# A change to a kernel

A Trainium2 kernel in Tile. Each change is traced through the code before it is run; then its result is given, and at the end why.

## The inputs

From the reference program:

~~~python
D_MODEL = 1024
BATCH = 1
SEQ = 256
DEPTH = 2
CTX_LEN = 256
GRID_W = 64
NORM_EPS = 1e-6
LRU_WIDTH = D_MODEL
LRU_BLOCKS = 16
LRU_BLOCK_W = LRU_WIDTH // LRU_BLOCKS
CONV_WIDTH = 4
RGLRU_C = 8.0
GLA_HEADS = 4
GLA_DK = D_MODEL // 2 // GLA_HEADS
GLA_DV = D_MODEL // GLA_HEADS
GLA_GATE_RANK = 16
GLA_TAU = 16.0
GLA_CHUNK = 64
ATT_HEADS = 8
ATT_KV_HEADS = 2
ATT_GROUP = ATT_HEADS // ATT_KV_HEADS
HEAD_DIM = 128
Q_BLOCK = 128
ROPE_THETA = 10000.0
ROPE_AXIS_DIM = HEAD_DIM // 2
D_FF = 4 * D_MODEL
N_BRANCHES = 3
BRANCH_WIDTH = D_MODEL
PROJ_WIDTHS = (LRU_WIDTH, LRU_WIDTH,
               GLA_HEADS * GLA_DK, GLA_HEADS * GLA_DK, GLA_HEADS * GLA_DV, GLA_HEADS * GLA_DV, 2 * GLA_GATE_RANK,
               ATT_HEADS * HEAD_DIM, ATT_KV_HEADS * HEAD_DIM, ATT_KV_HEADS * HEAD_DIM,
               N_BRANCHES * D_MODEL)
PROJ_SPLITS = tuple(sum(PROJ_WIDTHS[:i + 1]) for i in range(len(PROJ_WIDTHS) - 1))
D_PROJ = sum(PROJ_WIDTHS)
~~~

The reference program's inputs, by name, type and shape:

~~~text
x: float32 [1, 256, 1024]
c: float32 [1, 1024]
ctx: float32 [1, 256, 1024]
c_ctx: float32 [1024]
mod_w: float32 [2, 1024, 6144]
mod_b: float32 [2, 6144]
norm1_g: float32 [2, 1024]
norm2_g: float32 [2, 1024]
w_in: float32 [2, 1024, 9760]
conv_w: float32 [2, 4, 1024]
conv_b: float32 [2, 1024]
lru_a_w: float32 [2, 2, 16, 64, 64]
lru_a_b: float32 [2, 2, 1024]
lru_x_w: float32 [2, 2, 16, 64, 64]
lru_x_b: float32 [2, 2, 1024]
lru_lambda: float32 [2, 2, 1024]
gla_gate_w: float32 [2, 2, 16, 512]
gla_gate_b: float32 [2, 2, 512]
gla_norm_g: float32 [2, 256]
q_norm_g: float32 [2, 128]
k_norm_g: float32 [2, 128]
w_branch: float32 [2, 3, 1024, 1024]
w_out: float32 [2, 1024, 1024]
mlp_w1: float32 [2, 1024, 4096]
mlp_w2: float32 [2, 4096, 1024]
~~~

## The kernel

This version passes the check below. Parts that the changes do not touch are left out, as marked.

~~~python
from contextlib import ExitStack, nullcontext
import concourse.bass as bass
import concourse.tile as tile
from concourse import mybir
from concourse._compat import with_exitstack
F32 = mybir.dt.float32
F32R = mybir.dt.float32r
U32 = mybir.dt.uint32
AF = mybir.ActivationFunctionType
ALU = mybir.AluOpType
PSUM = bass.MemoryType.PSUM
D = 1024
KT = 8
T = 512
EPS = 1e-6
# ... lines 16 to 22 stand in the diff
E_KC, E_QC, E_O, E_NEW, E_DEC, E_K, E_V, E_KT, E_PT, E_XP = "V", "S", "S", "S", "G", "S", "S", "V", "V", "S"
# ... lines 24 to 32 stand in the diff
O_AQ, O_AK, O_AV, O_BG = 5152, 6176, 6432, 6688
PCOLS = {}
_n = 0
for _name, _w in (("n1", 8), ("n2", 8), ("modb", 48), ("cw", 32), ("cb", 8), ("ab", 16), ("xb", 16),
                  ("lam", 16), ("gb", 8), ("gng", 2), ("qg", 1), ("kg", 1)):
    PCOLS[_name] = (_n, _n + _w)
    _n += _w
NPAR = _n
def weight_order(l):
    o = []
    o += [("in", O_LY + 128 * i) for i in range(8)]
    o += [("in", O_LX + 128 * i) for i in range(8)]
    def head(h):
        return ([("in", O_GK + 128 * h), ("in", O_GQ + 128 * h)]
                + [("tok", O_GV + 256 * h, j) for j in range(2)]
                + [("in", O_GR + 256 * h), ("in", O_GR + 256 * h + 128)])
    def merge(b, i):
        return [("br", b, i), ("in", O_BG + 1024 * b + 128 * i)]
    for h in range(2):
        o += head(h)
    for i in range(4):
        o += merge(0, i)
# ... lines 55 to 77 left out
def trunk_kernel(ctx: ExitStack, tc: tile.TileContext, out: bass.AP, d: dict):
    nc = tc.nc
    V, S, G, P = nc.vector, nc.scalar, nc.gpsimd, nc.tensor
    const = ctx.enter_context(tc.tile_pool(name="const", bufs=1))
    wraw = ctx.enter_context(tc.tile_pool(name="wraw", bufs=WRB))
    wsp = ctx.enter_context(tc.tile_pool(name="wsp", bufs=WSPB))
    hp = ctx.enter_context(tc.tile_pool(name="hp", bufs=1))
    yp = ctx.enter_context(tc.tile_pool(name="yp", bufs=2))
    bigp = ctx.enter_context(tc.tile_pool(name="bigp", bufs=1))
    lp = ctx.enter_context(tc.tile_pool(name="lp", bufs=1))
    t2 = ctx.enter_context(tc.tile_pool(name="t2", bufs=NT2))
    t1 = ctx.enter_context(tc.tile_pool(name="t1", bufs=NT1))
    g2 = ctx.enter_context(tc.tile_pool(name="g2", bufs=G2B))
    sm = ctx.enter_context(tc.tile_pool(name="sm", bufs=2))
    ps_mm = ctx.enter_context(tc.tile_pool(name="ps_mm", bufs=PMM, space=PSUM))
    ps_mx = ctx.enter_context(tc.tile_pool(name="ps_mx", bufs=8 - PMM, space=PSUM))
    def tmp():
        return t2.tile([128, 512], F32, name="t2")
    def gtmp():
        return g2.tile([128, 512], F32, name="g2")
    def tmp1(dt=F32, shape=(128, 256)):
        return t1.tile(list(shape), dt, name="t1")
    def rsqrt(dst, src, scale, eps):
        n = src.shape[-1]
        V.tensor_scalar(dst, src, scale, eps, op0=ALU.mult, op1=ALU.add)
        G.tensor_tensor(dst, dst, mhalf[:, :n], op=ALU.pow)
    def cp(e):
        return {"V": V.tensor_copy, "S": S.copy, "G": G.tensor_copy}[e]
    def mx():
        return ps_mx.tile([128, 512], F32, name="mx")
    ident = const.tile([128, 128], F32, name="ident")
# ... lines 109 to 111 left out
    cs = const.tile([128, KT, 32], F32, name="cs")
    ones = const.tile([128, 128], F32, name="ones")
    meanc = const.tile([128, 1], F32, name="meanc")
    epsc = const.tile([128, 1], F32, name="epsc")
# ... lines 116 to 124 left out
    pick = const.tile([128, 2, 32], F32, name="pick")
# ... lines 126 to 128 left out
    def pc(l, name, a=0, n=None):
        lo, hi = PCOLS[name]
        return par[:, l, lo + a:hi if n is None else lo + a + n]
    th = const.tile([128, KT, 2], F32, name="th")
    S.activation(th, c8, AF.Tanh, scale=0.5)
    V.scalar_tensor_tensor(th, th, 1.0, c8, op0=ALU.add, op1=ALU.mult)
    V.tensor_scalar(cs[:, :, 0:2], th, 0.5, None, op0=ALU.mult)
    def load_x():
        x = bigp.tile([128, KT, T], F32, name="big")
        for k in range(0, KT, 2):
            nc.sync.dma_start(x[:, k:k + 2, :], d["xt"][:, k:k + 2, :])
        return x
    x1 = load_x()
    nc.sync.dma_start(par, d["par"])
    order = {(l,) + w: i for i, (l, w) in enumerate((l, w) for l in range(NL) for w in weight_order(l))}
    def weight(*key, hi=None, lo=None, ahead=AHEAD):
        with tc.high_priority(ahead):
            r = wraw.tile([128, 1024], F32, name="wraw")
            nc.sync.dma_start(r, d["wt"][order[key]])
            wh = wsp.tile([128, 1024], F32R, name="wh")
            wl = wsp.tile([128, 1024], F32R, name="wl")
            if hi == "V":
                V.tensor_copy(wh, r)
            else:
# ... lines 153 to 176 stand in the diff
        V.tensor_tensor(lo, src, hi.bitcast(F32), op=ALU.subtract)
    modT = [lp.tile([128, 48, 2], F32, name=f"modT{l}") for l in range(NL)]
    def mod_cols(l, n, terms, nk, dsts):
        ps = mx()
# ... lines 181 to 206 stand in the diff
                        S.activation(a, t, AF.Copy, scale=c)
                    elif b:
                        V.scalar_tensor_tensor(a, t, c, a, op0=ALU.mult, op1=ALU.add)
# ... lines 210 to 219 stand in the diff
        if u < 2:
            nc.sync.dma_start(t, src.rearrange("p k (h c) -> p k h c", h=2)[:, :, :, 256 * h:256 * h + 256])
        else:
            nc.sync.dma_start(t.rearrange("p k h c -> p k (h c)"), src[:, :, 512 * h:512 * h + 512])
# ... lines 224 to 230 stand in the diff
        acc = tmp()
        S.activation(acc[:, :n], x[:, 0, c0:c1], AF.Square)
        for k in range(1, KT):
            sq = tmp()
            S.activation(sq[:, :n], x[:, k, c0:c1], AF.Square)
            V.tensor_tensor(acc[:, :n], acc[:, :n], sq[:, :n], op=ALU.add)
        ps = mx()
        for t in range(nt):
            P.matmul(ps[:, t:t + 1], acc[:, 128 * t:128 * t + 128], meanc, start=True, stop=True)
        rs = sm.tile([128, 4], F32, name="rs")
        rsqrt(rs[:, :nt], ps[:, :nt], 1.0 / D, EPS)
        pb = mx()
        for t in range(nt):
            dg = tmp1()
            V.tensor_scalar(dg[:, :128], ident, rs[:, t:t + 1], None, op0=ALU.mult)
            P.matmul(pb[:, 128 * t:128 * t + 128], ones, dg[:, :128], start=True, stop=True)
        sb = tmp()
        S.copy(sb[:, :n], pb[:, :n])
        return pb, sb
    def norm_mul(l, which):
        a = sm.tile([128, 8, 2], F32, name="amul")
        g = pc(l, "n1" if which == 1 else "n2").unsqueeze(2).to_broadcast([128, 8, 2])
        return (hp.tile([128, KT, T], F32R, name="hh"), hp.tile([128, KT, T], F32R, name="hl"), a, g)
    def norm_apply(l, which, x, c0, c1, st, hn, ks):
        n = c1 - c0
        sh0, sc0 = (0, 8) if which == 1 else (24, 32)
        hh, hl, a, g = hn
# ... lines 258 to 278 left out
    st = norm_stats(x1, 0)
# ... lines 280 to 290 left out
    S.activation(la, la, AF.Exp, scale=-1.0)
    V.tensor_scalar(lb, la, 2.0, None, op0=ALU.add)
    V.reciprocal(lb, lb)
    V.tensor_tensor(la, la, lb, op=ALU.mult)
    V.tensor_tensor(lb, la, la, op=ALU.mult)
    V.tensor_scalar(lc, lb, 1.0 / 17, 1.0 / 15, op0=ALU.mult, op1=ALU.add)
    for n in (13, 11, 9, 7, 5, 3, 1):
        V.tensor_tensor(lc, lc, lb, op=ALU.mult)
        V.tensor_scalar(lc, lc, 1.0 / n, None, op0=ALU.add)
    V.tensor_tensor(lc, lc, la, op=ALU.mult)
    V.tensor_scalar(lam, lam, -1.0, 0.0, op0=ALU.mult, op1=ALU.max)
    V.scalar_tensor_tensor(lam, lc, 2.0, lam, op0=ALU.mult, op1=ALU.add)
# ... lines 303 to 305 left out
    lo_, _ = PCOLS["ab"]
    _, hi_ = PCOLS["xb"]
    V.tensor_scalar(habx, par[:, :, lo_:hi_], 0.5, None, op0=ALU.mult)
    for l in range(NL):
        last = l == NL - 1
        c0 = 256 if last else 0
        n0 = T - c0
        x = x1
        hh, hl = hn1[:2]
        if l == 0:
            nc.sync.dma_start(masks, d["masks"])
            nc.sync.dma_start(rmask, d["rmask"])
        def ytiles(tag):
            if last:
                y = yp.tile([128, KT, T], F32R, name="yp", tag=tag)
                return Tokens(y, 0), Tokens(y, 256)
            return (Tokens(yp.tile([128, KT, T], F32R, name="yh"), 0), Tokens(yp.tile([128, KT, T], F32R, name="yl"), 0))
        y1h, y1l = ytiles("yh")
        ge = {}
        ws_ = [yp.tile([128, 4, 2, T], F32, name="lru", tag=t) for t in ("yh", "yl")]
        ws_.append((yp if last else bigp).tile([128, 4, 2, T], F32, name="lru", tag="yl" if last else "big"))
        def gate_y(i):
            w = first[i] if l == 0 and i < 2 else weight(l, "in", O_LY + 128 * i, hi=E_LYH)
# ... lines 329 to 335 stand in the diff
            xp = t2.tile([128, 2, 260], F32, name="xp", tag="t2")
            G.memset(xp[:, :, 0:1], 0.0)
            G.memset(xp[:, :, 257:260], 0.0)
            cp(E_XP)(xp[:, :, 1:257], ps.rearrange("p (s t) -> p s t", s=2))
            xc3 = xc.rearrange("p (s t) -> p s t", s=2)
            V.tensor_scalar(xc3, xp[:, :, 0:256], pc(l, "cw", i, 1), pc(l, "cb", i, 1), op0=ALU.mult, op1=ALU.add)
# ... lines 342 to 347 stand in the diff
            nc.sync.dma_start(gw, d["lruw"][l, i])
            rt, tt, ix = (t[:, i % 4] for t in ws_)
# ... lines 350 to 358 stand in the diff
        def lru_decay(i):
            rt, tt, ix = (t[:, i % 4] for t in ws_)
            for dd in range(2):
                c2m = c2[:, l, 0, 8 * dd + i:8 * dd + i + 1]
                a2 = tmp()
                S.activation(rt[:, dd, :], rt[:, dd, :], AF.Exp, scale=c2m, bias=c2m)
                G.tensor_tensor(a2, rt[:, dd, :], rt[:, dd, :], op=ALU.mult)
                V.scalar_tensor_tensor(tt[:, dd, :], a2, 1.0, tt[:, dd, :], op0=ALU.add, op1=ALU.mult)
        def lru_scan(i):
            rt, tt, ix = (t[:, i % 4] for t in ws_)
            for dd in range(2):
                a, u, h = rt[:, dd, :], tt[:, dd, :], ix[:, dd, :]
                G.tensor_tensor(u, u, h, op=ALU.mult)
                if dd == 0:
                    V.tensor_tensor_scan(h, a, u, 0.0, op0=ALU.mult, op1=ALU.add)
                else:
                    V.tensor_tensor_scan(h[:, 255::-1], a[:, 255::-1], u[:, 255::-1], 0.0, op0=ALU.mult, op1=ALU.add)
                    V.tensor_tensor_scan(h[:, 511:255:-1], a[:, 511:255:-1], u[:, 511:255:-1], h[:, 0:1],
                                         op0=ALU.mult, op1=ALU.add)
            y = rt[:, 0, c0:]
            V.tensor_tensor(y, ix[:, 0, c0:], ix[:, 1, c0:], op=ALU.add)
            G.tensor_tensor(y, y, ge[i], op=ALU.mult)
            split_to(y1h[:, i, c0:], y1l[:, i, c0:], y)
        def gla_z():
            wz = tmp1(F32, (128, KT, 32))
            nc.sync.dma_start(wz, d["wz"][l])
            wzs = t2.tile([128, KT, 64], F32R, name="wzs", tag="t2")
            split_to(wzs[:, :, :32], wzs[:, :, 32:], wz)
            pz = mx()
            for k in range(KT):
                def hi():
                    P.matmul(pz[:64, :], wzs[:, k, :], hh[:, k, :], start=k == 0, stop=k == KT - 1)
                if k == 0:
                    hi()
                P.matmul(pz[:32, :], wzs[:, k, :32], hl[:, k, :], start=False, stop=False)
                if k:
                    hi()
            zt = tmp()
            zs = t2.tile([128, 512], F32R, name="zs", tag="t2")
            S.copy(zt[:32, :], pz[32:64, :])
            V.tensor_tensor(zt[:32, :], pz[:32, :], zt[:32, :], op=ALU.add)
            S.copy(zs[:32, :], zt[:32, :])
            S.copy(zs[64:96, :], zt[:32, :])
            V.tensor_tensor(zs[32:64, :], zt[:32, :], zs[:32, :].bitcast(F32), op=ALU.subtract)
            return zs
        def c64(t):
            return t.rearrange("p (c t) -> p c t", c=8)
        def gla_gates(h):
            gts = []
            eb = sm.tile([128, 2, 512], F32, name="eb", bufs=EBB)
            gwr = tmp1(F32, (128, 2, 128))
            nc.sync.dma_start(gwr[:96], d["glaw"][l, :, :, 128 * h:128 * h + 128])
            gws = tmp1(F32R, (128, 2, 128))
            S.copy(gws[:96], gwr[:96])
            V.tensor_tensor(gws[64:96], gwr[64:96], gws[64:96].bitcast(F32), op=ALU.subtract)
            for dd in range(2):
                pg = mx()
                P.matmul(pg, gws[:96, dd, :], zs[:96, :], start=True, stop=True)
                bz = pc(l, "gb", 4 * dd + h, 1)
                e, g = eb[:, dd, :], tmp()
                S.activation(e, pg, AF.Abs, bias=bz)
                V.tensor_scalar(g, pg, bz, 0.0, op0=ALU.add, op1=ALU.min)
                gts.append((e, g))
            S.activation(eb, eb, AF.Exp, scale=-1.0)
            S.activation(eb, eb, AF.Ln, bias=1.0)
            bs = []
            for dd, (e, g) in enumerate(gts):
                V.tensor_tensor(g, g, e, op=ALU.subtract)
                if dd == 0:
                    V.tensor_tensor_scan(e, rmask, g, 0.0, op0=ALU.mult, op1=ALU.add)
                else:
# ... lines 430 to 473 stand in the diff
            st = [[None] * 4 for _ in range(2)]
            pts, qhs = [], []
            for dd in range(2):
                b = c64(bs[dd])
                il, im = (63, 31) if dd == 0 else (0, 32)
                f0, f1 = (0, 1) if dd == 0 else (1, 0)
                bl = b[:, :, il:il + 1]
                bm = b[:, lo:, im:im + 1]
                e2, e1 = tmp(), tmp()
                V.tensor_tensor(c64(e2), bl.to_broadcast([128, 8, 64]), b, op=ALU.subtract)
                S.activation(e2, e2, AF.Exp, scale=1.0 / 16)
                S.activation(e1, bs[dd], AF.Exp, scale=1.0 / 16)
                e1p = e1.rearrange("p (t f c) -> p t f c", t=4, f=2)
                dec = sm.tile([128, 4, 2], F32, name="dec")
                cp(E_DEC)(dec, e1p[:, :, :, il])
                e2p = e2.rearrange("p (t f c) -> p t f c", t=4, f=2)
                kp = k_.rearrange("p (t f c) -> p t f c", t=4, f=2)
                qp = q_.rearrange("p (t f c) -> p t f c", t=4, f=2)
                kh = e2
                khp = kh.rearrange("p (t f c) -> p t f c", t=4, f=2)
                V.tensor_tensor(khp, kp, e2p, op=ALU.mult)
                kc = tmp1(F32, (128, 4, 64))
                cp(E_KC)(kc, khp[:, :, f0, :])
                V.tensor_tensor(khp[:, :, f0, :], kc, dec[:, :, f1].unsqueeze(2).to_broadcast([128, 4, 64]),
# ... lines 498 to 500 left out
                qh = e1
                qhp = qh.rearrange("p (t f c) -> p t f c", t=4, f=2)
                V.tensor_tensor(qhp[:, t0:], qp[:, t0:], e1p[:, t0:], op=ALU.mult)
                qc = tmp1(F32, (128, 4, 64))
                cp(E_QC)(qc[:, t0:], qhp[:, t0:, f1, :])
                V.tensor_tensor(qhp[:, t0:, f1, :], qc[:, t0:],
                                dec[:, t0:, f0].unsqueeze(2).to_broadcast([128, 4 - t0, 64]), op=ALU.mult)
                qhs.append(qh)
                em, en = tmp(), tmp()
                V.tensor_tensor(c64(em)[:, lo:], b[:, lo:], bm.to_broadcast([128, nq, 64]), op=ALU.subtract)
                S.activation(en[:, c0:], em[:, c0:], AF.Exp, scale=-1.0 / 16)
# ... lines 512 to 552 stand in the diff
            rs = sm.tile([128, 4], F32, name="grs")
            on = [tmp1() for _ in range(4 - t0)]
# ... lines 555 to 582 stand in the diff
            pg = gemm(weight(l, "in", O_BG + 1024 * b + 128 * i), hh, hl, c0)
            g = gtmp()
            S.activation(g[:, c0:], pg, AF.Tanh, scale=0.5)
            if b == 0:
                V.scalar_tensor_tensor(m[:, i, :], g[:, c0:], 1.0, pb, op0=ALU.add, op1=ALU.mult)
            else:
                V.scalar_tensor_tensor(g[:, c0:], g[:, c0:], 1.0, pb, op0=ALU.add, op1=ALU.mult)
# ... lines 590 to 600 stand in the diff
        nc.sync.dma_start(cst, d["ropec"])
        tab = [tmp().rearrange("p (a b c) -> p a b c", a=2, b=2) for _ in range(2)]
        for a in range(2):
            for b in range(2):
                V.tensor_tensor(tab[a][:, b], cst[:, b],
                                rt_[:, 2 * a + b:2 * a + b + 1, :].to_broadcast([128, 2, 128]), op=ALU.mult)
        def rope(dst, src, a, t):
            tw = tmp1()
            s3 = src.rearrange("p (h x) -> p h x", h=2)
            d3 = dst.rearrange("p (h x) -> p h x", h=2)
            s5 = src.rearrange("p (q f x) -> p q f x", q=4, f=2)
# ... lines 612 to 615 left out
            V.tensor_tensor(d3, s3, tab[a][:, 0, t].unsqueeze(1).to_broadcast([128, 2, 128]), op=ALU.mult)
            V.tensor_tensor(dst, dst, tw, op=ALU.add)
        ssk = sm.tile([128, 8], F32, name="ssk")
        ks = [tmp1() for _ in range(4)]
        ws = [weight(l, "tok", O_AK, j) for j in range(2)]
        for t in range(4):
            ps = gemm_tok(ws, hh, hl, t)
# ... lines 623 to 636 left out
        kT = []
        for j in range(2):
            pt = mx()
            for t in range(4):
                P.transpose(pt[:, 128 * t:128 * t + 128], ks[t][:, 128 * j:128 * j + 128], ident)
            k_ = tmp()
# ... lines 643 to 646 left out
        av = []
# ... lines 648 to 651 left out
        y3h, y3l = ytiles("yl")
        t0 = c0 // 128
        def gqa_q(j):
            qT = []
            ssq = sm.tile([128, 4, 4 - t0], F32, name="ssq")
            for g in range(2):
                ws = [weight(l, "tok", O_AQ + 512 * j + 256 * g, a) for a in range(2)]
                qs = {}
                for t in range(t0, 4):
                    ps = gemm_tok(ws, hh, hl, t)
                    q = tmp1()
                    for a in range(2):
                        S.activation(q[:, 128 * a:128 * a + 128], ps[:, 128 * a:128 * a + 128], AF.Square,
                                     accum_out=ssq[:, 2 * g + a, t - t0:t - t0 + 1])
                    if t < 2:
                        S.copy(q, ps)
                    else:
                        rope(q, ps, 0, t - 2)
                    qs[t] = q
                for a in range(2):
                    pt = mx()
                    for t in range(t0, 4):
                        P.transpose(pt[:, 128 * t:128 * t + 128], qs[t][:, 128 * a:128 * a + 128], ident)
                    q = tmp()
                    if not last:
                        S.activation(q[:, :256], pt[:, :256], AF.Copy, scale=pc(l, "qg"))
                    S.copy(q[:, 256:], pt[:, 256:])
                    qT.append(q)
# ... lines 680 to 694 stand in the diff
                    p = tmp()
                    S.activation(p[:, :128 * nk], psc[:, :128 * nk], AF.Exp, scale=r, bias=mxs[:, 1:2],
# ... lines 697 to 733 stand in the diff
            x = load_x()
        def residual(i, ps, s0, a, b):
            for s in range(a // 256, b // 256):
                c = slice(256 * s, 256 * s + 256)
                V.scalar_tensor_tensor(x[:, i, c], ps[:, 256 * s - a:256 * s - a + 256], s0[:, i, s:s + 1], x[:, i, c],
                                       op0=ALU.mult, op1=ALU.add)
        hn = None
        halves = ((256, 512),) if last else ((0, 256), (256, 512))
        if last:
            mq = [mod_load(l, 5, h, ("yh", "yl")[h]) for h in range(2)]
        for a, b in halves:
            for i in range(8):
                residual(i, gemm(weight(l, "out", i), mh, ml, a, b), ga, a, b)
            if hn is None:
                hn = norm_mul(l, 2)
            if last:
                mod_half(l, 5, 0, mq[0])
            with tc.high_priority(NHP):
# ... lines 752 to 757 stand in the diff
        hid = {}
        def up(c, i, a, b):
            uh, ul = hid[c]
            ps = gemm(weight(l, "w1", 8 * c + i), hh, hl, a, b)
            r, r2 = gtmp()[:, :b - a], gtmp()[:, :b - a]
            S.activation(r, ps, AF.Relu)
            V.scalar_tensor_tensor(r2, ps, 0.0, r, op0=ALU.max, op1=ALU.mult)
            split_to(uh[:, i, a:b], ul[:, i, a:b], r2)
        def down(c, i, a, b):
            residual(i, gemm(weight(l, "w2", c, i), *hid[c], a, b), modT[l][:, 40:48, :], a, b)
        for c in range(5):
            if c < 4:
                hid[c] = ytiles(("yh", "yl")[c % 2])
                n = NSPL if c == 0 and not last else 0
                for a, b in halves:
                    for i in range(n):
                        up(c, i, a, b)
# ... lines 775 to 801 stand in the diff
    import numpy as np
    f = np.float32
    A = {k: np.asarray(v) for k, v in inp.items()}
    a = {}
    def ktile(w, c, n):
        return w[:, c:c + n].reshape(8, 128, n).transpose(1, 0, 2)
    tiles = []
    for l in range(NL):
        for w in weight_order(l):
            if w[0] == "in":
                tiles.append(ktile(A["w_in"][l], w[1], 128))
            elif w[0] == "tok":
                tiles.append(ktile(A["w_in"][l], w[1], 256)[:, 4 * w[2]:4 * w[2] + 4])
            elif w[0] == "br":
                tiles.append(ktile(A["w_branch"][l, w[1]], 128 * w[2], 128))
            elif w[0] == "out":
                tiles.append(ktile(A["w_out"][l], 128 * w[1], 128))
            elif w[0] == "w1":
                tiles.append(ktile(A["mlp_w1"][l], 128 * w[1], 128))
            else:
                tiles.append(ktile(A["mlp_w2"][l][1024 * w[1]:1024 * w[1] + 1024], 128 * w[2], 128))
# ... lines 823 to 848 left out
    for dd in range(2):
# ... lines 850 to 855 left out
    for dd in range(2):
# ... lines 857 to 889 left out
~~~

## The check

Each version is built for the chip and then run in the instruction-level simulator with its race detector on. The run must end, and the outputs must be finite and agree with the reference within bounds. A version can fail by a data race, a semaphore race, a deadlock, NaN or inf, wrong values, a read of memory that it has not written, or a refusal by the build. The simulator fills memory that was never written with NaN and refuses most reads of bytes that still belong to an earlier tile. Tile gives a tile its slot at its first write; tiles of one tag take their slots in the order in which the code first writes them, while other ready work may be reordered; a deadlock over slots is found when the kernel is built.

## Change 1, to the kernel above

~~~diff
--- before.py
+++ after.py
@@ -16,7 +16,7 @@
 NT2, NT1 = 10, 14
 LYS0, LYS1 = (3, 2, 2, 1, 0), (3, 2, 2, 1, 0)
 MG = (0, 0, 4, 8, 8), (0, 0, 4, 8, 8)
-QORD = "q0q1mumsummsummmm", "q0q1mmmmmmmm"
+QORD = "q0mmfq1mmmfummm", "q0mmfq1mmmmmmf"
 WSPB, EBB, G2B, WRB = 3, 1, 3, 3
 NSPL = 5
 WQ = 1
@@ -24,9 +24,13 @@
 E_LYH, E_LXH, E_LXL = "S", "V", "V"
 PMM = 4
 NHP = 800
-MODM = (1,), (0, 3)
 GZP, G0P = 2, 6
 AHEAD = 800
+L_SM, L_PT = 4.0, 1.5
+L_CV, L_LG = 4.0, 1.0
+L_GE, L_GS, L_GT, L_GU, L_GP, L_GO, L_GN, L_GY = 7.0, 0.5, 0.8, 0.5, 1.5, 0.6, 1.5, 0.5
+LSEQ = "yyyxxxyyxzxyyxxygxkqvsrLkqvsrmmmmkqvsrmmmmkqvsr", "yyyxxxyyxzxyyxxygxkqvsrLkqvsrmmmmkqvsrmmmmkqvsr"
+M_A, M_K, M_S = 300, 1.5, 2.0
 NDVE = (0, 2, 5)
 NL = 2
 O_LX, O_LY, O_GQ, O_GK, O_GV, O_GR, O_GZ = 0, 1024, 2048, 2560, 3072, 4096, 5120
@@ -153,24 +157,61 @@
                 S.copy(wh, r)
             (G if lo == "G" else V).tensor_tensor(wl, r, wh.bitcast(F32), op=ALU.subtract)
         return wh, wl
+    clock = [0.0]
+    tasks = []
+    busy = [False]
+    def mm(o, a, b, **kw):
+        clock[0] += b.shape[-1] * (4 if b.dtype == F32 else 1) / 2400
+        P.matmul(o, a, b, **kw)
+    def tp(o, a):
+        clock[0] += a.shape[-1] * 2 / 2400
+        P.transpose(o, a, ident)
+    def step(t):
+        busy[0] = True
+        try:
+            t[0] = clock[0] + next(t[1])
+        except StopIteration:
+            tasks.remove(t)
+        busy[0] = False
+    def tick():
+        while not busy[0] and tasks:
+            t = min(tasks, key=lambda t: t[0])
+            if t[0] > clock[0]:
+                break
+            step(t)
+    def spawn(gen):
+        tasks.append([clock[0], gen])
+    def finish(done=lambda: not tasks):
+        while not done():
+            t = min(tasks, key=lambda t: t[0])
+            clock[0] = max(clock[0], t[0])
+            step(t)
+    done = set()
+    def need(l, *us):
+        finish(lambda: all((l, u) in done for u in us))
+    def chain(*gens):
+        for g in gens:
+            yield from g
     def gemm(w, xh, xl, c0, c1=T):
         wh, wl = (a.rearrange("p (k m) -> p k m", k=8) for a in w)
         n = c1 - c0
         ps = ps_mm.tile([128, 512], F32, name="mm")
         for k in range(KT):
             a, b = xh[:, k, c0:c1], xl[:, k, c0:c1]
-            P.matmul(ps[:, :n], wh[:, k, :], a, start=k == 0, stop=False)
-            P.matmul(ps[:, :n], wh[:, k, :], b, start=False, stop=False)
-            P.matmul(ps[:, :n], wl[:, k, :], a, start=False, stop=k == KT - 1)
+            tick()
+            mm(ps[:, :n], wh[:, k, :], a, start=k == 0, stop=False)
+            mm(ps[:, :n], wh[:, k, :], b, start=False, stop=False)
+            mm(ps[:, :n], wl[:, k, :], a, start=False, stop=k == KT - 1)
         return ps[:, :n]
     def gemm_tok(ws, hh, hl, tt):
         ps = ps_mm.tile([128, 512], F32, name="mm")
         c = slice(128 * tt, 128 * tt + 128)
         for k in range(KT):
             wh, wl = (a.rearrange("p (k m) -> p k m", k=4)[:, k % 4, :] for a in ws[k // 4])
-            P.matmul(ps[:, :256], hh[:, k, c], wh, start=k == 0, stop=False)
-            P.matmul(ps[:, :256], hh[:, k, c], wl, start=False, stop=False)
-            P.matmul(ps[:, :256], hl[:, k, c], wh, start=False, stop=k == KT - 1)
+            tick()
+            mm(ps[:, :256], hh[:, k, c], wh, start=k == 0, stop=False)
+            mm(ps[:, :256], hh[:, k, c], wl, start=False, stop=False)
+            mm(ps[:, :256], hl[:, k, c], wh, start=False, stop=k == KT - 1)
         return ps[:, :256]
     def split_to(hi, lo, src):
         S.copy(hi, src)
@@ -181,26 +222,32 @@
         for k in range(nk):
             w, r = terms(k)
             for j in range(4):
-                P.matmul(ps[32 * j:32 * j + 32, :n], w, r(n * j), start=k == 0, stop=k == nk - 1)
+                mm(ps[32 * j:32 * j + 32, :n], w, r(n * j), start=k == 0, stop=k == nk - 1)
         sb = tmp1()
         S.copy(sb[:, :n], ps[:, :n])
+        yield 0.8
         pt = mx()
         m = n // 128
         for i in range(m):
-            P.transpose(pt[:, 128 * i:128 * i + 128], sb[:, 128 * i:128 * i + 128], ident)
+            tp(pt[:, 128 * i:128 * i + 128], sb[:, 128 * i:128 * i + 128])
         src = pt[:, :n].rearrange("p (i j b) -> p j i b", i=m, j=4)[:, :, :, 0:2]
+        q = 4 // len(dsts)
         for h, o in enumerate(dsts):
-            dst = modT[l][:, o:o + 2 * m, :].rearrange("p (j i) b -> p j i b", j=2)
-            bia = pc(l, "modb", o, 2 * m).rearrange("p (j i) -> p j i", j=2).unsqueeze(3).to_broadcast([128, 2, m, 2])
-            V.tensor_tensor(dst, src[:, 2 * h:2 * h + 2], bia, op=ALU.add)
+            dst = modT[l][:, o:o + q * m, :].rearrange("p (j i) b -> p j i b", j=q)
+            bia = pc(l, "modb", o, q * m).rearrange("p (j i) -> p j i", j=q).unsqueeze(3).to_broadcast([128, q, m, 2])
+            V.tensor_tensor(dst, src[:, q * h:q * h + q], bia, op=ALU.add)
     def mod(l, u):
-        accs = []
         bs = (0, 1) if l == 0 or u < 2 else (1,)
         for j in range(2):
+            def load(k):
+                with tc.high_priority(M_A):
+                    t = tmp()
+                    nc.sync.dma_start(t, d["mod_w"][l, u][:, k, 512 * j:512 * j + 512])
+                return t
             acc = [tmp() for _ in bs]
+            nx = load(0)
             for k in range(KT):
-                t = tmp()
-                nc.sync.dma_start(t, d["mod_w"][l, u][:, k, 512 * j:512 * j + 512])
+                t, nx = nx, load(k + 1) if k + 1 < KT else None
                 for a, b in reversed(list(zip(acc, bs))):
                     c = cs[:, k, b:b + 1]
                     if k == 0:
@@ -210,10 +257,11 @@
                     else:
                         S.activation(t, t, AF.Copy, scale=c)
                         G.tensor_tensor(a, a, t, op=ALU.add)
-            accs.append(acc)
-        return lambda: mod_cols(
-            l, 256, lambda i: (pick[:, bs[i], :], lambda c: accs[c // 512][i][:, c % 512:c % 512 + 256]), len(bs),
-            (4 * u, 8 + 4 * u) if u < 2 else (8 * u, 8 * u + 4))
+                yield M_K
+            yield M_S
+            yield from mod_cols(l, 128, lambda i: (pick[:, bs[i], :], lambda c: acc[i][:, c:c + 128]), len(bs),
+                                (4 * u if j == 0 else 8 + 4 * u,) if u < 2 else (8 * u + 4 * j,))
+        done.add((l, u))
     def mod_load(l, u, h, tag):
         t = yp.tile([128, KT, 2, 256], F32, name="modw", tag=tag)
         src = d["mod_w"][l, u]
@@ -224,7 +272,9 @@
         return t
     def mod_half(l, u, h, t):
         dsts = (4 * u + 2 * h, 8 + 4 * u + 2 * h) if u < 2 else (8 * u + 4 * h, 8 * u + 4 * h + 2)
-        mod_cols(l, 128, lambda k: (cs[:, k, :], lambda c: t[:, k, c // 256, c % 256:c % 256 + 128]), KT, dsts)
+        for _ in mod_cols(l, 128, lambda k: (cs[:, k, :], lambda c: t[:, k, c // 256, c % 256:c % 256 + 128]), KT,
+                          dsts):
+            pass
     def norm_stats(x, c0, c1=T):
         n = c1 - c0
         nt = n // 128
@@ -329,7 +379,7 @@
             ps = gemm(w, hh, hl, c0)
             ge[i] = x[:, i, :256] if last else tmp()
             S.activation(ge[i], ps, AF.Gelu_apprx_tanh)
-        xcs = {}
+        xcs, at = {}, {}
         def lru_conv(i):
             ps = gemm(weight(l, "in", O_LX + 128 * i, hi=E_LXH, lo=E_LXL, ahead=AHEAD if l or i > 1 else 0), hh, hl, 0)
             xc = xcs[i] = tmp()
@@ -342,6 +392,7 @@
             for k in range(1, 4):
                 V.scalar_tensor_tensor(xc3, xp[:, :, k:k + 256], pc(l, "cw", 8 * k + i, 1), xc3,
                                        op0=ALU.mult, op1=ALU.add)
+            at[i] = clock[0] + L_CV
         def lru_gates(i):
             xc = xcs.pop(i)
             gw = sm.tile([128, 4, 128], F32, name="gw")
@@ -350,9 +401,10 @@
             for dd in range(2):
                 for q, dst in ((0, rt), (1, ix)):
                     pg = mx()
-                    P.matmul(pg, gw[:, 2 * dd + q, :], xc, start=True, stop=True)
+                    mm(pg, gw[:, 2 * dd + q, :], xc, start=True, stop=True)
                     S.activation(dst[:, dd, :], pg, AF.Tanh, scale=0.5,
                                  bias=habx[:, l, 16 * q + 8 * dd + i:16 * q + 8 * dd + i + 1])
+                    yield L_LG
                 c2p = c2[:, l, 1, 8 * dd + i:8 * dd + i + 1]
                 S.activation(tt[:, dd, :], rt[:, dd, :], AF.Tanh, scale=c2p, bias=c2p)
                 V.scalar_tensor_tensor(ix[:, dd, :], ix[:, dd, :], 1.0, xc, op0=ALU.add, op1=ALU.mult)
@@ -430,44 +482,44 @@
                     V.tensor_tensor_scan(e[:, ::-1], rmask, g[:, ::-1], 0.0, op0=ALU.mult, op1=ALU.add)
                 bs.append(e)
             return bs
-        LYS = LYS0, LYS1
-        ly = iter(range(8))
-        for j in range(LYS[l][0]):
-            gate_y(next(ly))
-        lru_conv(0)
-        for i in range(0, 8, 2):
-            lru_conv(i + 1)
-            lru_gates(i)
-            if i < 6:
-                lru_conv(i + 2)
-            lru_gates(i + 1)
-            for j in range(2):
-                lru_decay(i + j)
-            tt = ws_[1][:, i % 4:i % 4 + 2]
-            S.activation(tt, tt, AF.Sqrt, scale=0.25, bias=epsc)
-            for j in range(LYS[l][i // 2 + 1]):
-                gate_y(next(ly))
-            for j in range(2):
-                lru_scan(i + j)
-            if i == GZP:
-                zs = gla_z()
-            if i == G0P:
-                gates0 = gla_gates(0)
+        def lru():
+            for i in range(0, 8, 2):
+                for j in (i, i + 1):
+                    while at.get(j, 1e9) > clock[0]:
+                        yield 0.3
+                    yield from lru_gates(j)
+                for j in (i, i + 1):
+                    lru_decay(j)
+                tt = ws_[1][:, i % 4:i % 4 + 2]
+                S.activation(tt, tt, AF.Sqrt, scale=0.25, bias=epsc)
+                for j in (i, i + 1):
+                    while j not in ge:
+                        yield 0.3
+                    lru_scan(j)
+            done.add((l, "lru"))
         hg = sm.tile([128, 2], F32, name="hg")
         V.tensor_scalar(hg, pc(l, "gng"), 0.5, None, op0=ALU.mult)
-        y2h, y2l = ytiles("yl")
+        kq, vs, yr, bss = {}, {}, {}, {}
+        def gla_kq(h, i):
+            ps = gemm(weight(l, "in", (O_GK, O_GQ)[i] + 128 * h), hh, hl, (0, c0)[i])
+            t = kq[h, i] = tmp()
+            if i:
+                S.activation(t[:, c0:], ps, AF.Copy, scale=128.0 ** -0.5)
+            else:
+                cp(E_K)(t, ps)
+        def gla_v(h):
+            wv = [weight(l, "tok", O_GV + 256 * h, j) for j in range(2)]
+            vs[h] = [tmp1() for _ in range(4)]
+            for t in range(4):
+                cp(E_V)(vs[h][t], gemm_tok(wv, hh, hl, t))
+        def gla_r(h, j):
+            pr = gemm(weight(l, "in", O_GR + 256 * h + 128 * j), hh, hl, c0)
+            y = yr[h, j] = tmp()
+            S.activation(y[:, c0:], pr, AF.Tanh, scale=0.5)
+            V.scalar_tensor_tensor(y[:, c0:], y[:, c0:], 1.0, pr, op0=ALU.add, op1=ALU.mult)
         def gla(h):
-            bs = gla_gates(h) if h else gates0
-            pk = gemm(weight(l, "in", O_GK + 128 * h), hh, hl, 0)
-            k_ = tmp()
-            cp(E_K)(k_, pk)
-            pq = gemm(weight(l, "in", O_GQ + 128 * h), hh, hl, c0)
-            q_ = tmp()
-            S.activation(q_[:, c0:], pq, AF.Copy, scale=128.0 ** -0.5)
-            wv = [weight(l, "tok", O_GV + 256 * h, j) for j in range(2)]
-            v_ = [tmp1() for _ in range(4)]
-            for t in range(4):
-                cp(E_V)(v_[t], gemm_tok(wv, hh, hl, t))
+            bs = gla_gates(h) if h else bss[0]
+            k_, q_, v_ = kq[h, 0], kq[h, 1], vs[h]
             lo = c0 // 64
             nq = 8 - lo
             t0 = c0 // 128
@@ -512,41 +564,46 @@
                 S.activation(em[:, c0:], em[:, c0:], AF.Exp, scale=1.0 / 16)
                 V.tensor_tensor(em[:, c0:], em[:, c0:], q_[:, c0:], op=ALU.mult)
                 V.tensor_tensor(en[:, c0:], en[:, c0:], k_[:, c0:], op=ALU.mult)
+                yield L_GE
                 psc = mx()
                 for t in range(t0, 4):
                     c = slice(128 * t, 128 * t + 128)
-                    P.matmul(psc[:, c], en[:, c], em[:, c], start=True, stop=True)
+                    mm(psc[:, c], en[:, c], em[:, c], start=True, stop=True)
                 for t in range(t0, 4):
-                    P.matmul(psc[64 * f0:64 * f0 + 64, 128 * t + 64 * f1:128 * t + 64 * f1 + 64],
+                    mm(psc[64 * f0:64 * f0 + 64, 128 * t + 64 * f1:128 * t + 64 * f1 + 64],
                              kc[:, t, :], qc[:, t, :], start=True, stop=True)
                 pt = tmp().rearrange("p (t c) -> p t c", t=4)
                 G.memset(pt[:, t0:], 0.0)
                 V.copy_predicated(pt[:, t0:, :], masks[:, dd:dd + 1, :].to_broadcast([128, 4 - t0, 128]).bitcast(U32),
                                   psc.rearrange("p (t c) -> p t c", t=4)[:, t0:, :])
                 pts.append(pt)
+                yield L_GS
                 seq = (0, 1, 2, 3) if dd == 0 else (1, 0, 3, 2)
                 pkt = mx()
                 for t in seq[:3]:
-                    P.transpose(pkt[:, 128 * t:128 * t + 128], kh[:, 128 * t:128 * t + 128], ident)
+                    tp(pkt[:, 128 * t:128 * t + 128], kh[:, 128 * t:128 * t + 128])
                 kt = tmp()
                 if dd == 0:
                     cp(E_KT)(kt[:, :384], pkt[:, :384])
                 else:
                     S.copy(kt[:, :256], pkt[:, :256])
                     S.copy(kt[:, 384:], pkt[:, 384:])
+                yield L_GT
                 cur = None
                 for j, t in enumerate(seq):
                     st[dd][t] = cur
                     if j == 3:
                         break
                     pu = mx()
-                    P.matmul(pu[:, :256], kt[:, 128 * t:128 * t + 128], v_[t], start=True, stop=True)
+                    mm(pu[:, :256], kt[:, 128 * t:128 * t + 128], v_[t], start=True, stop=True)
                     new = tmp1()
                     if cur is None:
                         cp(E_NEW)(new, pu[:, :256])
                     else:
                         V.scalar_tensor_tensor(new, cur, decp[:, t:t + 1], pu[:, :256], op0=ALU.mult, op1=ALU.add)
                     cur = new
+                    yield L_GU
+            yield L_GP
             pt = tmp().rearrange("p (t c) -> p t c", t=4)
             V.tensor_tensor(pt[:, t0:], pts[0][:, t0:], pts[1][:, t0:], op=ALU.add)
             ss = sm.tile([128, 4], F32, name="gss")
@@ -555,28 +612,31 @@
             for t in range(t0, 4):
                 c = slice(128 * t, 128 * t + 128)
                 po = mx()
-                mm = [(pt[:, t, :], v_[t])]
-                mm += [(qhs[dd][:, c], st[dd][t]) for dd in range(2) if st[dd][t] is not None]
-                for j, (a, b) in enumerate(mm):
-                    P.matmul(po[:, :256], a, b, start=j == 0, stop=j == len(mm) - 1)
+                terms = [(pt[:, t, :], v_[t])]
+                terms += [(qhs[dd][:, c], st[dd][t]) for dd in range(2) if st[dd][t] is not None]
+                for j, (a, b) in enumerate(terms):
+                    mm(po[:, :256], a, b, start=j == 0, stop=j == len(terms) - 1)
                 o = on[t - t0]
                 S.activation(o, po[:, :256], AF.Square, accum_out=ss[:, t:t + 1])
                 cp(E_O)(o, po[:, :256])
+                yield L_GO
             rsqrt(rs[:, t0:], ss[:, t0:], 1.0 / 256, EPS)
             for t in range(t0, 4):
                 o = on[t - t0]
                 V.tensor_scalar(o, o, rs[:, t:t + 1], None, op0=ALU.mult)
+            while (h, 1) not in yr:
+                yield 0.3
+            yield L_GN
             for j in range(2):
-                pr = gemm(weight(l, "in", O_GR + 256 * h + 128 * j), hh, hl, c0)
-                y = tmp()
-                S.activation(y[:, c0:], pr, AF.Tanh, scale=0.5)
-                V.scalar_tensor_tensor(y[:, c0:], y[:, c0:], 1.0, pr, op0=ALU.add, op1=ALU.mult)
+                y = yr.pop((h, j))
                 po = mx()
                 for t in range(t0, 4):
-                    P.transpose(po[:, 128 * t:128 * t + 128], on[t - t0][:, 128 * j:128 * j + 128], ident)
+                    tp(po[:, 128 * t:128 * t + 128], on[t - t0][:, 128 * j:128 * j + 128])
                 V.scalar_tensor_tensor(y[:, c0:], po[:, c0:], hg[:, j:j + 1], y[:, c0:],
                                        op0=ALU.mult, op1=ALU.mult)
                 split_to(y2h[:, 2 * h + j, c0:], y2l[:, 2 * h + j, c0:], y[:, c0:])
+                yield L_GY
+            done.add((l, "gla", h))
         m = None
         def merge(b, i, yh, yl):
             pb = gemm(weight(l, "br", b, i), yh, yl, c0)
@@ -590,11 +650,38 @@
                 V.tensor_tensor(m[:, i, :], m[:, i, :], g[:, c0:], op=ALU.add)
             if b == 2:
                 split_to(mh[:, i, c0:], ml[:, i, c0:], m[:, i, :])
-        m = x[:, :, :256] if last else bigp.tile([128, KT, T], F32, name="big")
-        for h in range(4):
-            gla(h)
-            for i in range(MG[l][h], MG[l][h + 1]):
-                merge(0, i, y1h, y1l)
+        mi = iter(range(8))
+        h = 0
+        ly, lx = iter(range(8)), iter(range(8))
+        spawn(lru())
+        for c in LSEQ[l]:
+            if c == "y":
+                gate_y(next(ly))
+            elif c == "x":
+                lru_conv(next(lx))
+            elif c == "z":
+                zs = gla_z()
+            elif c == "g":
+                bss[0] = gla_gates(0)
+            elif c in "kq":
+                gla_kq(h, "kq".index(c))
+            elif c == "v":
+                gla_v(h)
+            elif c == "s":
+                if h:
+                    finish(lambda: (l, "gla", h - 1) in done)
+                spawn(gla(h))
+            elif c == "r":
+                for j in range(2):
+                    gla_r(h, j)
+                h += 1
+            elif c == "L":
+                finish(lambda: (l, "lru") in done)
+                y2h, y2l = ytiles("yl")
+                m = x[:, :, :256] if last else bigp.tile([128, KT, T], F32, name="big")
+            elif c == "m":
+                merge(0, next(mi), y1h, y1l)
+        finish()
         rt_ = tmp().rearrange("p (a b) -> p a b", a=4)
         nc.sync.dma_start(rt_, d["ropeg"][l])
         cst = tmp().rearrange("p (a b c) -> p a b c", a=2, b=2)
@@ -680,15 +767,14 @@
             rs = sm.tile([128, 4, 4 - t0], F32, name="rsq")
             rsqrt(rs.rearrange("p a b -> p (a b)"), ssq.rearrange("p a b -> p (a b)"), 1.0, 128.0 * EPS)
             return qT, rs
-        def attend(j, qT, rs):
-            for g in range(4):
+        def attend(j, gs, qT, rs):
+            for g in gs:
                 po = mx()
                 for t in range(t0, 4):
                     nk = 4 if t >= 2 else 2
                     r = rs[:, g, t - t0:t - t0 + 1]
                     psc = mx()
-                    P.matmul(psc[:, :128 * nk], qT[g][:, 128 * t:128 * t + 128], kT[j][:, :128 * nk],
-                             start=True, stop=True)
+                    mm(psc[:, :128 * nk], qT[g][:, 128 * t:128 * t + 128], kT[j][:, :128 * nk], start=True, stop=True)
                     mxs = sm.tile([128, 4], F32, name="mxs", bufs=4)
                     V.tensor_reduce(mxs[:, 0:1], psc[:, :128 * nk], axis=mybir.AxisListType.X, op=ALU.max)
                     V.tensor_scalar(mxs[:, 1:2], mxs[:, 0:1], r, -1.0, op0=ALU.mult, op1=ALU.mult)
@@ -697,37 +783,37 @@
                                  accum_out=mxs[:, 2:3])
                     V.reciprocal(mxs[:, 3:4], mxs[:, 2:3])
                     V.tensor_scalar(p[:, :128 * nk], p[:, :128 * nk], mxs[:, 3:4], None, op0=ALU.mult)
+                    yield L_SM
                     pt = mx()
                     for i in range(nk):
-                        P.transpose(pt[:, 128 * i:128 * i + 128], p[:, 128 * i:128 * i + 128], ident)
+                        tp(pt[:, 128 * i:128 * i + 128], p[:, 128 * i:128 * i + 128])
                     pT = tmp()
                     cp(E_PT)(pT[:, :128 * nk], pt[:, :128 * nk])
+                    yield L_PT
                     for i in range(nk):
-                        P.matmul(po[:, 128 * t:128 * t + 128], av[i][:, 128 * j:128 * j + 128],
-                                 pT[:, 128 * i:128 * i + 128], start=i == 0, stop=i == nk - 1)
+                        mm(po[:, 128 * t:128 * t + 128], av[i][:, 128 * j:128 * j + 128],
+                           pT[:, 128 * i:128 * i + 128], start=i == 0, stop=i == nk - 1)
                 split_to(y3h[:, 4 * j + g, c0:], y3l[:, 4 * j + g, c0:], po[:, c0:])
-        units = iter(range(2, 6) if l == 0 else ())
-        sums = []
         mi = iter(range(8))
         qs = {}
         for st_ in QORD[l]:
             if st_ == "q":
                 qs[len(qs)] = gqa_q(len(qs))
             elif st_ in "01":
-                attend(int(st_), *qs[int(st_)])
+                for g in ((0, 1), (2, 3)):
+                    spawn(attend(int(st_), g, *qs[int(st_)]))
+            elif st_ == "f":
+                finish()
             elif st_ == "m":
                 merge(1, next(mi), y2h, y2l)
             elif st_ == "u" and l == 0:
-                sums.append(mod(0, next(units)))
-            elif st_ == "s" and l == 0:
-                sums.pop(0)()
+                spawn(chain(*(mod(0, u) for u in range(2, 6))))
+        if l:
+            finish()
         mh, ml = ytiles("yh")
         for i in range(8):
             merge(2, i, y3h, y3l)
-            if l == 0 and i in MODM[0]:
-                sums.append(mod(0, next(units)))
-            if l == 0 and i in MODM[1]:
-                sums.pop(0)()
+        need(l, 2)
         ga = sm.tile([128, 8, 2], F32, name="ga1")
         V.tensor_scalar(ga, modT[l][:, 16:24, :], 0.5, None, op0=ALU.mult)
         if l == 0:
@@ -752,6 +838,8 @@
                 st = norm_stats(x, a, b)
             if last:
                 mod_half(l, 5, 1, mq[1])
+                done.add((l, 5))
+            need(l, 3, 4)
             with tc.high_priority(NHP):
                 norm_apply(l, 2, x, a, b, st, hn, range(8))
         hh, hl = hn[:2]
@@ -775,27 +863,22 @@
                 for i in range(n, 8):
                     up(c, i, c0, T)
             if c == 0:
-                sums += [mod(0, u) for u in units]
+                need(l, 5)
             if c == 4 and not last:
+                need(1, 0, 1)
                 hn1 = norm_mul(l + 1, 1)
                 for a, b in halves[::-1]:
                     for i in range(8):
                         down(3, i, a, b)
                     with tc.high_priority(NHP):
                         norm_apply(l + 1, 1, x, a, b, norm_stats(x, a, b), hn1, range(8))
-                for f in sums:
-                    f()
             elif c > 0:
                 for i in range(8):
                     down(c - 1, i, c0, T)
-                    if i in (3, 7) and sums:
-                        sums.pop(0)()
                     if c == 4:
                         nc.sync.dma_start(out[:, i, :], x[:, i, 256:])
-            if l == 0 and 1 <= c < 4:
-                sums.append(mod(1, 2 * c - 2))
-                if c < 3:
-                    sums.append(mod(1, 2 * c - 1))
+            if l == 0 and c == 0:
+                spawn(chain(*(mod(1, u) for u in range(5))))
         x1 = x
 _DIN = ("wt", "mod_w", "xt", "cs", "par", "lruw", "glaw", "wz", "ropeg", "ropec", "ident", "masks", "rmask")
 def layout(inp):
~~~

### Trace

1. Hunks, in order.
- QORD is rewritten, MODM removed, delay constants and LSEQ added. `NT2, NT1 = 10, 14` stays.
- A clock, a task list, `mm`/`tp`, `tick`/`finish`/`need` are added. `tick()` runs inside `gemm` and `gemm_tok`.
- `mod_cols` and `mod` become generators: t2, t1, mx, modT.
- `mod_half` drains `mod_cols`.
- `lru_conv` sets `at`, and `lru_gates` yields.
- `lru()`, `gla_kq`, `gla_v`, `gla_r` are new. `gla` takes k, q, v and r ready-made (t2, t1) and yields.
- The main loop walks LSEQ. `y2h` and `m` are made at "L".
- `attend` runs as two tasks per `j`.
- `need` and `spawn` replace `sums` in the merge and MLP parts.

2. `mod_cols` shapes. One call now covers 512 columns: n=128, m=1, q=4, four row groups reading `acc[:, 128*j:...]`. The destination is `o:o + 4` with o = 4u or 8+4u (8u or 8u+4 for u >= 2). The old call wrote the same columns in two runs of four. `mod_half` passes two dsts, so q=2, as before. Indices agree.

3. Are modT columns written in code before they are read? `need(l, 2)` precedes `ga`, `need(l, 3, 4)` precedes `norm_apply`, `need(l, 5)` precedes any `down`, and `need(1, 0, 1)` precedes the next norm. Units (0,2..5) are spawned at "u" and (1,0..4) at c == 0. For layer 1, `done.add((l, 5))` follows `mod_half`. Each `need` has a task that satisfies it.

4. Can `gla(0)` reach `y2h` before "L" assigns it? A 512-column gemm costs 24 × 512/2400 = 5.12. In layer 0, x7 ends, then `at[7]` is 4 later. `lru_gates(7)` takes about 6, so lru ends during k or q of head 0, before "s". In layer 1 it ends during v. `gla(0)` needs 19.6 of delays before its `L_GP`, so "L" comes first. Closed, and the same order frees `ws_` before `ytiles("yl")` and `m`.

5. t1 (14 slots). Head 0 holds v 4, states 3 + 3, and head 1's v 4: 14. Before `on[0]` is written, the `po` matmuls for t=0 finish with v0 and `st[1][0]`, so two slots come free. It fits.

6. t2 (10 slots; `tmp`, `xp`, `wzs` and `zs` share the tag). In the lru phase of layer 0, near y7: ge 4 to 7, `zs`, xc5, xc6 make 7, with a short `a2` beside them. Fits. In attention: kT 2, `tab` 2, qT 4, and one `p` or `pT` for each of two tasks make 10. `p` is released by the transposes before `pT` is written. Fits.

7. t2 inside `gla`, layer 0, head 0, spawn at 0. r0 starts with `tick()`, so the first step emits dd=0's e2, e1, em, en; next time 7.0. r0 ends at 5.12 and writes `yr[0,0]`. In r1 the ticks are 5.12, 5.76, 6.40, 7.04. At 7.04 psc costs 1.28 (8.32), and the transposes run at once (8.64). The three `pu` steps fall at 9.28, 10.35 and 11.41. At 12.48, the last tick of r1, dd=1 is emitted.
Live then: zs, k, q, qh0, pt0, yr0, and the new e2, e1, em, en: exactly 10. `yr[0,1]` follows in code. It is the eleventh, but k and q are released by V work that needs no further t2 tile. Layer 0 passes here by one tick.
Afterwards, with k and q of head 1: zs, qh0, pt0, pt1, qh1, yr0, yr1, k', q', kt make 10. Fits.

8. The same in layer 1, where c0 = 256. `gla_r` calls `gemm(..., hh, hl, c0)` with n=256, so each costs 2.56. The first step of `gla(0)` again emits dd=0 at 0 and yields `L_GE` = 7.0. r0 ends at 2.56 and r1 at 5.12, so both `yr[0,0]` and `yr[0,1]` are written before dd=0's psc is even coded. dd=1 comes later still, during head 1's k gemm, near 11.84 (its last tick, before k' is written).
Is there room for dd=1's four tiles? Live before them:
- zs, read by `gla_gates` of heads 1 to 3, all later in code.
- k and q, both read again in dd=1.
- qh0 (`qhs[0]`), read by the `po` matmuls.
- pt0, read by the sum after `L_GP`.
- yr0 and yr1, read in the final loop.
That is 7. e2, e1 and em bring it to 10, and `en` is the eleventh.

9. Can any of the ten be released without `en`?
- k: its last read is `V.tensor_tensor(en..., en..., k_...)`, which needs en.
- q: its last read is `em * q_`, after `S.activation(em, em, Exp)` overwrites em. That must follow en's read of em, so it needs en.
- em: read by en and then by psc.
- e2 (kh): its last read is the transposes into `pkt`. These read only kh, so could they run ahead? `pkt` is an mx tile, coded after dd=1's `psc = mx()`, and tiles of one tag are first written in code order. `psc` is first written by `mm(psc[:, c], en[:, c], em[:, c], ...)`, so `pkt` waits for en as well.
- e1 (qh1), qh0, pt0, yr0, yr1: read after dd=1's psc, whose copy feeds pts[1].
- zs: head 1's gates come after `finish(lambda: (l, "gla", h - 1) in done)`, so their `g` tiles and mx tiles follow en and psc.
Every release waits for `en`, and `en` waits for a slot. A slot cycle.

10. Could the left-out lines 498 to 500 change this? They end the kh product and evidently make `decp`; they are not visible. None of the printed reads listed in step 9 disappears through them. The former code computed `y` only at the end of `gla`, so dd=1 held zs, k, q, qh0, pt0 and four tiles: 9 of 10.

11. Remaining places. PSUM groups of tasks use mx, the gemms use ps_mm, so an interleaved matmul starts no group in an open gemm bank. `eb` has one buffer, and the next head's gates follow the previous head's end. Merge counts are 8 in each string.

12. Weighing. The order of the first writes is fixed by the code, so the shortage in layer 1, head 0 does not depend on a schedule. The forecast is a slot deadlock over tag t2 found at the build. What could overturn it is a release rule finer than the printed lines show.

Verdict before the run: it deadlocks (chance of passing: 7 in 100).

### Result

The version deadlocked.

~~~text
DeadlockException: Deadlock detected!
Tile wh_12160 (needed by I-12162, InstTensorCopy from kernel.py::157) is waiting for a slot of tag 'wh' (without tag= or offset=, a tile's tag is its name) of pool 'wsp' (bufs=3); all of that tag's slots are held by wh_11899, wh_11905, wh_12080.
Tile wraw_12307 (needed by I-12308, InstDMACopy from kernel.py::151) is waiting for a slot of tag 'wraw' (without tag= or offset=, a tile's tag is its name) of pool 'wraw' (bufs=3); all of that tag's slots are held by wraw_12158, wraw_12192, wraw_12237.
Tile t2_11853 (needed by I-11855, InstActivation from kernel.py::563) is waiting for a slot of tag 't2' (without tag= or offset=, a tile's tag is its name) of pool 't2' (bufs=10); all of that tag's slots are held by t2_11485, t2_11566, t2_11696, t2_11743, t2_11777, t2_11802, t2_11835, t2_11836, t2_11852, zs_11023.
Tile mm_12040 (needed by I-12041, InstMatmult from kernel.py::165) is waiting for a slot of tag 'mm' (without tag= or offset=, a tile's tag is its name) of pool 'ps_mm' (bufs=4); all of that tag's slots are held by mm_11787, mm_11870, mm_11939, mm_11988.
If the tiles on a line above must be live at the same time, raise bufs= for their tag or give some of them another tag.
  line 968, in kernel: with tile.TileContext(nc) as tc:
~~~

## Trying a fix

Steps 8 and 9 found this: `t2_11853` is `en` for dd=1 in layer 1, head 0, refused at line 563 with ten holders, among them `t2_11743` and `t2_11777`, the two `yr` tiles. Each uses 256 of 512 columns there; a repair has to pack both into one slot.

~~~diff
--- before.py
+++ after.py
@@ -500,5 +500,5 @@
         hg = sm.tile([128, 2], F32, name="hg")
         V.tensor_scalar(hg, pc(l, "gng"), 0.5, None, op0=ALU.mult)
-        kq, vs, yr, bss = {}, {}, {}, {}
+        kq, vs, yr, bss, yt = {}, {}, {}, {}, {}
         def gla_kq(h, i):
             ps = gemm(weight(l, "in", (O_GK, O_GQ)[i] + 128 * h), hh, hl, (0, c0)[i])
@@ -515,7 +515,9 @@
         def gla_r(h, j):
             pr = gemm(weight(l, "in", O_GR + 256 * h + 128 * j), hh, hl, c0)
-            y = yr[h, j] = tmp()
-            S.activation(y[:, c0:], pr, AF.Tanh, scale=0.5)
-            V.scalar_tensor_tensor(y[:, c0:], y[:, c0:], 1.0, pr, op0=ALU.add, op1=ALU.mult)
+            if j == 0 or not last:
+                yt[0] = tmp()
+            y = yr[h, j] = yt[0][:, 256 * j:256 * j + 256] if last else yt[0][:, :]
+            S.activation(y, pr, AF.Tanh, scale=0.5)
+            V.scalar_tensor_tensor(y, y, 1.0, pr, op0=ALU.add, op1=ALU.mult)
         def gla(h):
             bs = gla_gates(h) if h else bss[0]
@@ -633,7 +635,7 @@
                 for t in range(t0, 4):
                     tp(po[:, 128 * t:128 * t + 128], on[t - t0][:, 128 * j:128 * j + 128])
-                V.scalar_tensor_tensor(y[:, c0:], po[:, c0:], hg[:, j:j + 1], y[:, c0:],
+                V.scalar_tensor_tensor(y, po[:, c0:], hg[:, j:j + 1], y,
                                        op0=ALU.mult, op1=ALU.mult)
-                split_to(y2h[:, 2 * h + j, c0:], y2l[:, 2 * h + j, c0:], y[:, c0:])
+                split_to(y2h[:, 2 * h + j, c0:], y2l[:, 2 * h + j, c0:], y)
                 yield L_GY
             done.add((l, "gla", h))
~~~

In every head of layer 1 the set before dd=1 becomes zs, k, q, qh0, pt0 and one shared tile: 6, and e2, e1, em, en make exactly 10. Afterwards k' and q' wait only for releases by `en`, `em` and psc, which need no later t2 tile. Layer 0 keeps its tiles and its order, and no space is added. The remaining risk is a fault that the stop hid further on: the attention part of layer 1 fills t2 to 10 as well, and no values have been compared yet. Chance of passing: 77 in 100.

The patched version passed the check.

The run confirms the closed cycle and, for the check, the attention count in layer 1; the patched version was not run on a chip. The patch cures the fault and keeps the early `gla_r`. Packing is one repair and not the only one, as the try's "has to" suggests: coding `gla_r` later, or one more t2 slot where SBUF has room, would also leave `en` a slot. The try's count also holds only for heads 0 to 2: `zs` is last read by `gla_gates` of head 3, so head 3 needs 9 of 10. In layer 1 the patch gives up the separate release of the two r tiles, which now leave together. Layer 0 is untouched: its second `yr` tile still comes one tick after dd=1, so a change to `LSEQ` or a delay needs a recount.

## Why change 1 failed

The rule comes from the message: a tile's first write waits while every slot of its tag is held, and it deadlocks when each holder's release depends on that write. Before the change, y was first written at the end of `gla`, behind dd=1. That left nine of the ten slots in use at this peak.

On a chip. The build stops while the instructions are being ordered, so no program exists and nothing reaches a chip.

The trace in hindsight. The forecast was right. Step 9 decided it: ten live tiles, each traced to a release behind `en`, after step 8 dated both `yr` tiles before dd=0's `psc`. Step 8's 11.84 recounts: `psc` at 7.04, transposes in the same tick, `pu` steps at 8.64, 9.71 and 10.77, dd=1 at 11.84, the eighth tick of head 1's k gemm.

One sentence of step 4 is false, without effect on the verdict: in layer 1 `lru` does not end during v. Between q (11566) and qh0 (11696) lie 129 ids, exactly q's scaling, v's 120, the first r gemm's weight and tile, and `e2`, so no `lru` code falls in v; it ended by the q gemm, and "L" still comes first. Step 10 rested on left-out lines around `decp`, and the message, naming the `en` line, settles that they free nothing in time.

The patched version leaves layer 0 as it was and passes with ten t2 slots, which bears out step 7's fit there and step 6's in attention.

To carry over. When a change moves a long-lived tile's first write ahead of a phase that shares its tag, recount the live tiles at that phase's peak for each layer's own widths. Shorter gemms in one layer can shift a cooperative task and put one more tile in front.
